# MLA attention phase: causal row-maximum path and the attention task stream reworked

A Trainium2 kernel in Tile, reviewed for correctness before it was run.

## The reference

~~~python
import math
import jax, jax.numpy as jnp
from jax import lax
import numpy as np
D_MODEL = 1024
BATCH = 1
SEQ = 2048
DEPTH = 1
PLE_DIM = 256
ROPE_THETA = 10000.0
RMS_EPS = 1e-6
Q_BLOCK = 128
D_MIX = D_MODEL
DIFF_WIDTH = D_MIX // 2
DIFF_HEADS = 4
DIFF_HD = DIFF_WIDTH // (2 * DIFF_HEADS)
MLA_WIDTH = D_MIX - DIFF_WIDTH
MLA_HEADS = 8
MLA_NOPE = 64
MLA_ROPE = 32
MLA_V = MLA_WIDTH // MLA_HEADS
MLA_Q_LORA = 384
MLA_KV_LORA = 128
SPLIT_SIZES = (DIFF_WIDTH, DIFF_WIDTH, DIFF_WIDTH, DIFF_WIDTH,
               MLA_Q_LORA, MLA_KV_LORA, MLA_ROPE, MLA_WIDTH)
D_IN = sum(SPLIT_SIZES)
kernel_name = "hymba_diffattn_mla_parallel_heads"
def rms_norm(x, g):
    xf = x.astype(jnp.float32)
    y = xf * lax.rsqrt(jnp.mean(xf * xf, axis=-1, keepdims=True) + RMS_EPS)
    return (y * g.astype(jnp.float32)).astype(x.dtype)
def rope(x, pos):
    d = x.shape[-1]
    inv = ROPE_THETA ** (-jnp.arange(0, d, 2, dtype=jnp.float32) / d)
    ang = pos.astype(jnp.float32)[..., None] * inv
    cos = jnp.cos(ang)[:, :, None, :]
    sin = jnp.sin(ang)[:, :, None, :]
    xf = x.astype(jnp.float32)
    x1, x2 = xf[..., : d // 2], xf[..., d // 2:]
    return jnp.concatenate([x1 * cos - x2 * sin, x2 * cos + x1 * sin], axis=-1).astype(x.dtype)
def to_blocks(t):
    b, s = t.shape[:2]
    return t.reshape(b, s // Q_BLOCK, Q_BLOCK, *t.shape[2:]).swapaxes(0, 1)
def from_blocks(t):
    nb, b, blk = t.shape[:3]
    return t.swapaxes(0, 1).reshape(b, nb * blk, *t.shape[3:])
def causal_probs(scores, start, seq):
    q_idx = start + jnp.arange(Q_BLOCK)
    k_idx = jnp.arange(seq)
    mask = k_idx[None, :] <= q_idx[:, None]
    return jax.nn.softmax(jnp.where(mask, scores, -jnp.inf), axis=-1)
def diff_attention(q, k, v, lam, pos):
    b, s, h, _, d = q.shape
    q = rope(q.reshape(b, s, 2 * h, d), pos).reshape(b, s, h, 2, d)
    k = rope(k.reshape(b, s, 2 * h, d), pos).reshape(b, s, h, 2, d)
    scale = d ** -0.5
    def block(args):
        qb, start = args
        sc = jnp.einsum('bqhmd,bkhmd->mbhqk', qb, k).astype(jnp.float32) * scale
        pr = causal_probs(sc, start, s)
        a = pr[0] - lam * pr[1]
        return jnp.einsum('bhqk,bkhe->bqhe', a.astype(v.dtype), v)
    starts = jnp.arange(s // Q_BLOCK) * Q_BLOCK
    return from_blocks(lax.map(block, (to_blocks(q), starts)))
def mla_attention(q_nope, q_rope, k_nope, k_rope, v):
    s = q_nope.shape[1]
    scale = (MLA_NOPE + MLA_ROPE) ** -0.5
    def block(args):
        qn, qr, start = args
        sc = (jnp.einsum('bqhd,bkhd->bhqk', qn, k_nope)
              + jnp.einsum('bqhr,bkr->bhqk', qr, k_rope)).astype(jnp.float32) * scale
        pr = causal_probs(sc, start, s)
        return jnp.einsum('bhqk,bkhd->bqhd', pr.astype(v.dtype), v)
    starts = jnp.arange(s // Q_BLOCK) * Q_BLOCK
    return from_blocks(lax.map(block, (to_blocks(q_nope), to_blocks(q_rope), starts)))
def setup_inputs(seed: int = 0) -> dict:
    key = jax.random.key(seed)
    ks = jax.random.split(key, 16)
    nrm = jax.random.normal
    f32 = jnp.float32
    x = nrm(ks[0], (BATCH, SEQ, D_MODEL), f32)
    p = nrm(ks[1], (DEPTH, BATCH, SEQ, PLE_DIM), f32)
    offset = jax.random.randint(ks[2], (BATCH, 1), 0, 1024, dtype=jnp.int32)
    positions = (offset + jnp.arange(SEQ, dtype=jnp.int32)[None, :]).astype(jnp.int32)
    norm_g = 1.0 + 0.02 * nrm(ks[3], (DEPTH, D_MODEL), f32)
    w_in = nrm(ks[4], (DEPTH, D_MODEL, D_IN), f32) * D_MODEL ** -0.5
    diff_lambda = 0.1 * nrm(ks[5], (DEPTH, 4, DIFF_HD), f32)
    diff_subln_g = 1.0 + 0.02 * nrm(ks[6], (DEPTH, 2 * DIFF_HD), f32)
    mla_q_norm_g = 1.0 + 0.02 * nrm(ks[7], (DEPTH, MLA_Q_LORA), f32)
    w_uq = nrm(ks[8], (DEPTH, MLA_Q_LORA, MLA_HEADS * (MLA_NOPE + MLA_ROPE)), f32) * MLA_Q_LORA ** -0.5
    mla_kv_norm_g = 1.0 + 0.02 * nrm(ks[9], (DEPTH, MLA_KV_LORA), f32)
    w_ukv = nrm(ks[10], (DEPTH, MLA_KV_LORA, MLA_HEADS * (MLA_NOPE + MLA_V)), f32) * MLA_KV_LORA ** -0.5
    w_out = nrm(ks[11], (DEPTH, D_MIX, D_MODEL), f32) * D_MIX ** -0.5
    w_ple = nrm(ks[12], (DEPTH, PLE_DIM, D_MODEL), f32) * PLE_DIM ** -0.5
    w_ple_gate = nrm(ks[13], (DEPTH, D_MODEL, D_MODEL), f32) * D_MODEL ** -0.5
    final_norm_g = 1.0 + 0.02 * nrm(ks[14], (D_MODEL,), f32)
    return {"x": x, "p": p, "positions": positions, "norm_g": norm_g, "w_in": w_in,
            "diff_lambda": diff_lambda, "diff_subln_g": diff_subln_g,
            "mla_q_norm_g": mla_q_norm_g, "w_uq": w_uq, "mla_kv_norm_g": mla_kv_norm_g,
            "w_ukv": w_ukv, "w_out": w_out, "w_ple": w_ple, "w_ple_gate": w_ple_gate,
            "final_norm_g": final_norm_g}
def reference(x, p, positions, norm_g, w_in, diff_lambda, diff_subln_g, mla_q_norm_g, w_uq,
              mla_kv_norm_g, w_ukv, w_out, w_ple, w_ple_gate, final_norm_g):
    b, s, _ = x.shape
    offsets = [int(o) for o in np.cumsum(SPLIT_SIZES)[:-1]]
    h = x
    for i in range(DEPTH):
        n = rms_norm(h, norm_g[i])
        proj = n @ w_in[i]
        dq, dk, dv, dgate, cq, ckv, kr, mgate = jnp.split(proj, offsets, axis=-1)
        lq1, lk1, lq2, lk2 = diff_lambda[i].astype(jnp.float32)
        lam_init = 0.8 - 0.6 * math.exp(-0.3 * i)
        lam = jnp.exp(jnp.sum(lq1 * lk1)) - jnp.exp(jnp.sum(lq2 * lk2)) + lam_init
        od = diff_attention(dq.reshape(b, s, DIFF_HEADS, 2, DIFF_HD),
                            dk.reshape(b, s, DIFF_HEADS, 2, DIFF_HD),
                            dv.reshape(b, s, DIFF_HEADS, 2 * DIFF_HD), lam, positions)
        od = rms_norm(od, diff_subln_g[i]) * (1.0 - lam_init)
        od = od.reshape(b, s, DIFF_WIDTH) * jax.nn.silu(dgate)
        q = (rms_norm(cq, mla_q_norm_g[i]) @ w_uq[i]).reshape(b, s, MLA_HEADS, MLA_NOPE + MLA_ROPE)
        q_nope = q[..., :MLA_NOPE]
        q_rope = rope(q[..., MLA_NOPE:], positions)
        kv = (rms_norm(ckv, mla_kv_norm_g[i]) @ w_ukv[i]).reshape(b, s, MLA_HEADS, MLA_NOPE + MLA_V)
        k_nope, v = kv[..., :MLA_NOPE], kv[..., MLA_NOPE:]
        k_rope = rope(kr[:, :, None, :], positions)[:, :, 0, :]
        om = mla_attention(q_nope, q_rope, k_nope, k_rope, v).reshape(b, s, MLA_WIDTH)
        om = om * jax.nn.silu(mgate)
        h = h + jnp.concatenate([od, om], axis=-1) @ w_out[i]
        h = h + (p[i] @ w_ple[i]) * jax.nn.sigmoid(h @ w_ple_gate[i])
    return rms_norm(h, final_norm_g)
_drawn_inputs = setup_inputs
def setup_inputs(seed=0):
    import zlib
    import numpy as np
    out = dict(_drawn_inputs(seed))
    spreads = {}
    factors = {'norm_g': 4.945,
     'diff_lambda': 3.1,
     'diff_subln_g': 8.0,
     'mla_q_norm_g': 8.0,
     'mla_kv_norm_g': 8.0,
     'final_norm_g': 2.873}
    for name, (base, spread) in spreads.items():
        noise = np.random.default_rng([zlib.crc32(name.encode()), seed]).standard_normal(out[name].shape)
        drawn = base * np.exp(spread * noise) if base else spread * noise
        out[name] = __import__('jax').numpy.asarray(drawn.astype(out[name].dtype))
    for name, factor in factors.items():
        out[name] = (out[name] * factor).astype(out[name].dtype)
    return out
~~~

## The kernel before

This version passed the check below.

Parts that the change does not touch are left out, as marked.

~~~python
from contextlib import ExitStack
import concourse.bass as bass
import concourse.tile as tile
from concourse import mybir
from concourse._compat import with_exitstack
F32 = mybir.dt.float32
F32R = mybir.dt.float32r
BF16 = mybir.dt.bfloat16
I32 = mybir.dt.int32
AF = mybir.ActivationFunctionType
ALU = mybir.AluOpType
AX = mybir.AxisListType
PSUM = bass.MemoryType.PSUM
DRAM = bass.MemoryType.DRAM
P = 128
S = 2048
D = 1024
KT = D // P
NB = S // P
NT = S // 512
EPS = 1e-6
LAM_INIT = 0.2
TWO_PI = 6.283185307179586
# ... lines 24 to 26 left out
MAGIC = 12582912.0
PI_LO = 3.1415925
MARGIN = 13
RHO = 0.95
SLACK = 0.8
QB = 2
HE = 6
WN = 6
PES = 4
PEL = (3,)
TAIL = 2
def merge(a, b):
    ta, tb = sum(c for c, _ in a) or 1, sum(c for c, _ in b) or 1
    i = j = 0
    fa = fb = 0.0
    while i < len(a) or j < len(b):
        if j >= len(b) or (i < len(a) and fa + a[i][0] / ta <= fb + b[j][0] / tb):
            fa += a[i][0] / ta
            a[i][1]()
            i += 1
        else:
            fb += b[j][0] / tb
            b[j][1]()
            j += 1
@with_exitstack
def tile_hymba(ctx, tc, a, out):
    nc = tc.nc
    V, A, G, T = nc.vector, nc.scalar, nc.gpsimd, nc.tensor
    dram = ctx.enter_context(tc.tile_pool(name="dram", bufs=1, space=DRAM))
    def scratch(name, shape, dt=F32):
        return dram.tile(shape, dt, name=name)
    dq_s = [[scratch(f"dq_s{m}{t}", [2, 4, P, 512]) for t in range(NT)] for m in range(2)]
    dv_s = [scratch(f"dv_s{t}", [512, 512]) for t in range(NT)]
    gate_s = [scratch(f"gate_s{b}", [P, D]) for b in range(NB)]
    tab_s = [scratch(f"tab_s{t}", [2, P, 512]) for t in range(NT)]
    rr_s = scratch("rr_s", [NB, P])
    kr_s = [scratch(f"kr_s{t}", [2, 32, 512]) for t in range(NT)]
    qr_s = [scratch(f"qr_s{t}", [2, 2, P, 512]) for t in range(NT)]
    zd_s = [scratch(f"zd_s{g}", [256, 512]) for g in range(NB // 2)]
    zm_s = [scratch(f"zm_s{t}", [512, 512]) for t in range(NT)]
    const = ctx.enter_context(tc.tile_pool(name="const", bufs=1))
    ident = const.tile([P, P], F32, name="ident")
    norm_g = const.tile([P, KT], F32, name="norm_g")
    nc.sync.dma_start(out=norm_g, in_=a["norm_g"])
    qg = const.tile([P, 3], F32, name="qg")
    kg = const.tile([P, 1], F32, name="kg")
    ident_b = const.tile([P, P], BF16, name="ident_b")
    mask_b = const.tile([P, P], BF16, name="mask_b")
    ones = const.tile([P, 1], F32, name="ones")
    V.memset(ones, 1.0)
    half = const.tile([P, NB], F32, name="half")
    V.memset(half, -0.5)
    hpi = const.tile([P, 1], F32, name="hpi")
    V.memset(hpi, TWO_PI / 4)
    r_all = const.tile([P, NB], F32, name="r_all")
    neglam = const.tile([P, 1], F32, name="neglam")
    sg = const.tile([P, P], F32, name="sg")
    def rsqrt_mean(dst, ss, n, w):
        V.tensor_scalar(dst, ss, scalar1=1.0 / n, scalar2=EPS, op0=ALU.mult, op1=ALU.add)
        G.tensor_tensor(dst, dst, half[:, :w], op=ALU.pow)
    def split_ps(hi, lo, ps):
        A.copy(hi, ps)
        V.tensor_sub(lo, ps, hi.bitcast(F32))
    xpool = ctx.enter_context(tc.tile_pool(name="xpool", bufs=6))
    upx = ctx.enter_context(ExitStack())
    with ExitStack() as c1:
        first = c1.enter_context(ExitStack())
        raw = first.enter_context(tc.tile_pool(name="p1raw", bufs=3))
        tab = first.enter_context(tc.tile_pool(name="p1t", bufs=1))
        sm = first.enter_context(tc.tile_pool(name="p1s", bufs=1))
        trig = c1.enter_context(tc.tile_pool(name="p1c", bufs=1, side="right"))
        cosn = trig.tile([P, NB, 16], F32, name="cosn")
        sinn = trig.tile([P, NB, 16], F32, name="sinn")
        wpool = c1.enter_context(tc.tile_pool(name="p1w", bufs=10, side="right"))
        ev = c1.enter_context(tc.tile_pool(name="p1ev", bufs=7, side="right"))
        ps = c1.enter_context(tc.tile_pool(name="p1ps", bufs=5, space=PSUM))
        pst = c1.enter_context(tc.tile_pool(name="p1pst", bufs=3, space=PSUM))
        xh = [None] * NT
        xl = [None] * NT
        sq = [None] * NT
        def load_x(t, k):
            if k == 0:
                tg = dict(tag="big") if t < 3 else dict(tag="vbig", bufs=2)
                xh[t] = xpool.tile([P, KT, 512], F32R, name=f"xh{t}", **tg)
                xl[t] = xpool.tile([P, KT, 512], F32R, name=f"xl{t}", **tg)
            xr = (raw if t > 0 else ev).tile([P, 512], F32, name="xr", tag="raw" if t > 0 else "e")
            nc.sync.dma_start(out=xr, in_=a["xT"][k * P:(k + 1) * P, t * 512:(t + 1) * 512])
            A.mul(xh[t][:, k], xr, norm_g[:, k:k + 1])
            if k == 0:
                sq[t] = tab.tile([P, 512], F32, name="sq", tag="sq")
                A.activation(sq[t], xr, AF.Square)
            else:
                s1 = ev.tile([P, 512], F32, name="s1", tag="e")
# ... lines 120 to 123 left out
        def load_w(c0, w, also=None):
            hs, ls_ = [], []
            for k in range(KT):
                if also is not None:
                    load_x(also, k)
                wr = raw.tile([P, 512], F32, name="wr", tag="raw")
                nc.sync.dma_start(out=wr[:, :w], in_=a["w_in"][k * P:(k + 1) * P, c0:c0 + w])
                h = wpool.tile([P, 512], F32R, name="wh", tag="wh")
                l = wpool.tile([P, 512], F32R, name="wl", tag="wl")
                V.tensor_copy(h[:, :w], wr[:, :w])
                V.tensor_sub(l[:, :w], wr[:, :w], h[:, :w].bitcast(F32))
                hs.append(h)
                ls_.append(l)
            return hs, ls_
        def mm_s(b, wh, wl, w):
            t, o = b // 4, (b % 4) * P
            pt = ps.tile([P, 512], F32, name="ps")
            for k in range(KT):
# ... lines 142 to 144 left out
                T.matmul(pt[:, :w], lhsT=l, rhs=wh[k][:, :w], start=False, stop=(k == KT - 1))
            return pt
        def norms(t):
            pn = pst.tile([P, 512], F32, name="pn", tag="tp")
            for j in range(4):
                T.matmul(pn[:, j:j + 1], lhsT=sq[t][:, j * P:(j + 1) * P], rhs=ones, start=True, stop=True)
            rt = r_all[:, 4 * t:4 * t + 4]
            rsqrt_mean(rt, pn[:, 0:4], D, 4)
        inv = sm.tile([P, 2], F32, name="inv", bufs=1)
        inv16 = sm.tile([P, 16], F32, name="inv16", bufs=1)
        pin = sm.tile([P, NB], I32, name="pin", bufs=1)
        pf = sm.tile([P, NB], F32, name="pf", bufs=1)
        def sincos(ang, cos, sin, shape):
            n = tab.tile(shape, F32, name="sc_n", tag="te", bufs=7)
            r = tab.tile(shape, F32, name="sc_r", tag="te", bufs=7)
# ... lines 160 to 168 left out
        def tables():
            mraw = ev.tile([P, P], F32, name="mraw", tag="e")
            nc.sync.dma_start(out=mraw, in_=a["c_mask"])
            V.tensor_copy(mask_b, mraw)
            ld = ev.tile([P, 4, 64], F32, name="ld", tag="e")
            nc.sync.dma_start(out=ld, in_=a["diff_lambda"].partition_broadcast(P))
            lp = ev.tile([P, 2, 64], F32, name="lp", tag="e")
            V.tensor_mul(lp, ld[:, 0::2, :], ld[:, 1::2, :])
            ls = sm.tile([P, 2], F32, name="ls", bufs=1)
# ... lines 178 to 181 left out
            rtp = pst.tile([P, 512], F32, name="rtp", tag="tp")
            T.transpose(rtp[:NB, :P], r_all, ident)
            rT = ev.tile([NB, P], F32, name="rT", tag="e")
# ... lines 185 to 187 left out
            for c in range(S // 256):
                sl = slice(c * 256, (c + 1) * 256)
                pi = tab.tile([P, 256], I32, name="pi", tag="te", bufs=7)
                nc.sync.dma_start(out=pi, in_=a["pos_row"][sl].partition_broadcast(P))
                rb = tab.tile([P, 256], F32, name="rb", tag="te", bufs=7)
                nc.sync.dma_start(out=rb, in_=rr_s[2 * c:2 * c + 2, :].rearrange("b p -> (b p)").partition_broadcast(P))
                ang = tab.tile([P, 256], F32, name="ang", tag="te", bufs=7)
                V.tensor_copy(ang, pi)
                V.tensor_scalar_mul(ang, ang, inv[:, 0:1])
                tcos = tab.tile([P, 256], F32, name="tcos", tag="te", bufs=7)
                tsin = tab.tile([P, 256], F32, name="tsin", tag="te", bufs=7)
# ... lines 199 to 207 left out
            angn = tab.tile([P, NB, 16], F32, name="angn", tag="te", bufs=7)
# ... lines 209 to 211 left out
        warm = sm.tile([P, 1], F32, name="warm", bufs=1)
# ... lines 213 to 218 left out
        def gate_evac(b, pt, c0, w, g0):
            gt = ev.tile([P, 512], F32, name="gt", tag="e")
# ... lines 221 to 235 left out
        for b in range(NB):
            pt = mm_s(b, *wg, 512)
            vt = ev.tile([P, 512], F32, name="vt", tag="e")
            A.mul(vt, pt, r_all[:, b:b + 1])
            nc.sync.dma_start(out=dv_s[b // 4][(b % 4) * P:(b % 4 + 1) * P, :], in_=vt)
        for m in range(2):
            wg, wn = wn, (load_w(512, 512) if m == 0 else load_w(2560, 272))
            for t in range(NT):
                tcos = tab.tile([P, 512], F32, name="tcos2", tag="tc")
                tsin = tab.tile([P, 512], F32, name="tsin2", tag="ts")
                nc.sync.dma_start(out=tcos, in_=tab_s[t][0])
                nc.sync.dma_start(out=tsin, in_=tab_s[t][1])
                for g in range(4):
                    pt = ps.tile([P, 512], F32, name="ps")
# ... lines 250 to 254 left out
                    t1 = ev.tile([P, 512], F32, name="t1", tag="e")
                    t2 = ev.tile([P, 512], F32, name="t2", tag="e")
# ... lines 257 to 261 left out
                    th = ev.tile([P, 512], F32R, name="th", tag="e")
                    tl = ev.tile([P, 512], F32R, name="tl", tag="e")
# ... lines 264 to 268 left out
        krn = [tab.tile([P, 8, 32], F32, name="krn", tag="te", bufs=7) for _ in range(2)]
        for b in range(NB):
            pt = mm_s(b, *wg, 272)
            gate_evac(b, pt, 32, 240, 512)
            kx = tab.tile([P, 32], F32, name="kx", tag="kx", bufs=2)
            A.mul(kx, pt[:, 0:32], r_all[:, b:b + 1])
            kt2 = tab.tile([P, 32], F32, name="kt2", tag="kt2", bufs=2)
# ... lines 276 to 282 left out
        def k_turn(t):
            tp = pst.tile([P, 512], F32, name="tpk", tag="tp")
            for j in range(4):
                T.transpose(tp[:32, j * P:(j + 1) * P], krn[t // 2][:, t % 2 * 4 + j], ident)
            kh = ev.tile([32, 512], F32R, name="krh", tag="e")
            kl = ev.tile([32, 512], F32R, name="krl", tag="e")
# ... lines 289 to 296 left out
        urt = [[wpool.tile([P, 2, 256], F32R, name="ur", tag=tg) for _ in range(2)] for tg in ("wh", "wl")]
        urh, url = ([x[k // 2][:, k % 2] for k in range(3)] for x in urt)
        for k in range(3):
            wr = raw.tile([P, 512], F32, name="wr2", tag="raw")
# ... lines 301 to 305 left out
        upw = upx.enter_context(tc.tile_pool(name="p2w", bufs=1, reuse_waits="tile"))
        uqh = upw.tile([P, 3, 512], F32R, name="uqh")
        uql = upw.tile([P, 3, 512], F32R, name="uql")
        uk = [[upw.tile([P, 512], F32R, name=f"uk{v}{i}") for i in range(2)] for v in range(2)]
        def load_up(src, g, hi, lo):
            wst = ev.tile([P, 512], F32, name="wst", tag="e")
# ... lines 312 to 316 left out
        for k in range(3):
            load_up(a["w_uq"][k * P:(k + 1) * P, 0:512], qg[:, k:k + 1], uqh[:, k], uql[:, k])
        cT = [None] * NT
        cxs, qns = {}, {}
        def latent(b):
            pt = mm_s(b, *wn, 512)
            cx = cxs[b] = ev.tile([P, 512], F32, name="cx", tag="e")
            A.mul(cx, pt, r_all[:, b:b + 1])
            s2 = ev.tile([P, 2], F32, name="s2", tag="s2", bufs=4)
            A.activation(pt[:, :384], cx[:, :384], AF.Square, accum_out=s2[:, 0:1])
            A.activation(pt[:, 384:], cx[:, 384:], AF.Square, accum_out=s2[:, 1:2])
            V.tensor_scalar(s2[:, 0:1], s2[:, 0:1], scalar1=1.0 / 384, scalar2=EPS, op0=ALU.mult, op1=ALU.add)
            V.tensor_scalar(s2[:, 1:2], s2[:, 1:2], scalar1=1.0 / 128, scalar2=EPS, op0=ALU.mult, op1=ALU.add)
            G.tensor_tensor(s2, s2, half[:, :2], op=ALU.pow)
            V.tensor_scalar_mul(cx[:, :384], cx[:, :384], s2[:, 0:1])
            V.tensor_scalar_mul(cx[:, 384:], cx[:, 384:], s2[:, 1:2])
        def turn(b):
            t, cx = b // 4, cxs[b]
            if b % 4 == 0:
                cT[t] = xpool.tile([P, 2, 4, 512], F32R, name=f"cT{t}", tag="big")
            tp = pst.tile([P, 4, P], F32, name="tpc", tag="tp")
            for j in range(4):
                T.transpose(tp[:, j], cx[:, j * P:(j + 1) * P], ident)
            o = (b % 4) * P
            split_ps(cT[t][:, 0, :, o:o + P], cT[t][:, 1, :, o:o + P], tp)
        def q_rotary(b):
            t, j = b // 4, b % 4
            pt = ps.tile([P, 512], F32, name="ps")
# ... lines 345 to 350 left out
            qn = ev.tile([P, 256], F32, name="qn", tag="e")
# ... lines 352 to 354 left out
            qt2 = ev.tile([P, 8, 32], F32, name="qt2", tag="e")
# ... lines 356 to 362 left out
        def q_turn(b):
            t, j, qn = b // 4, b % 4, qns.pop(b)
            tp = pst.tile([P, 2, P], F32, name="tpq", tag="tp")
            for hf in range(2):
                T.transpose(tp[:, hf], qn[:, hf * P:(hf + 1) * P], ident)
            qh = ev.tile([P, 2, P], F32R, name="qrh", tag="e")
            ql = ev.tile([P, 2, P], F32R, name="qrl", tag="e")
            split_ps(qh, ql, tp)
            for i, x in enumerate((qh, ql)):
                nc.sync.dma_start(out=qr_s[t][i, :, :, j * P:(j + 1) * P].rearrange("f p s -> p f s"), in_=x.bitcast(F32))
        turned, fresh = 0, []
        for b in range(NB + 3):
            n = min(b, NB, max(0, 2 * (b - 3)))
            if b < NB:
                latent(b)
# ... lines 378 to 386 left out
    def load_head(h):
        ts = list(range(NT)) if h % 2 == 0 else list(reversed(range(NT)))
        hd = heads[h] = {}
        def begin():
            for t in ts:
                tg = dict(tag="vbig", bufs=2) if h % 2 == 1 and t >= 2 else dict(tag="big")
                hd[t] = xpool.tile([P, 7, 512], F32R, name="hd", **tg)
        def one(t, m, i):
            for j in range(2 + i * 2):
                nc.sync.dma_start(out=hd[t][64 * (j % 2):64 * (j % 2) + 64, 3 * m + i + j // 2].bitcast(F32),
                                  in_=dq_s[i][t][j // 2 if i == 1 else j, h, m * 64:(m + 1) * 64, :])
        def val(t):
            nc.sync.dma_start(out=hd[t][:, 6].bitcast(F32).rearrange("p (j d) -> p j d", d=P),
                              in_=dv_s[t][:, h * P:(h + 1) * P].rearrange("(j p) d -> p j d", p=P))
        tasks = [(0, begin)] + [(0.5, lambda t=t, m=m, i=i: one(t, m, i)) for m in range(2) for i in range(2) for t in ts]
        return tasks + [(0.1, lambda t=t: val(t)) for t in ts]
    SC_M = 96.0 ** -0.5
    with ExitStack() as c2:
        wp = c2.enter_context(tc.tile_pool(name="p2k", bufs=1, reuse_waits="tile"))
        sb = c2.enter_context(tc.tile_pool(name="p2s", bufs=2, reuse_waits="tile"))
        ps_m = c2.enter_context(tc.tile_pool(name="p2psm", bufs=2, space=PSUM, reuse_waits="tile"))
        ps_s = c2.enter_context(tc.tile_pool(name="p2pss", bufs=4, space=PSUM, reuse_waits="tile"))
        ps_o = c2.enter_context(tc.tile_pool(name="p2pso", bufs=1, space=PSUM, reuse_waits="tile"))
        kall = [xpool.tile([P, 2, NT, 512], F32R, name=f"kall{e}", tag="big") for e in range(2)]
        vall = [xpool.tile([P, 2, 4, 4, 130], F32R, name=f"vall{e}", tag="vbig", bufs=2) for e in range(2)]
        KH = [[kall[e][:, 0, t] for t in range(NT)] for e in range(2)]
        KL = [[kall[e][:, 1, t] for t in range(NT)] for e in range(2)]
        kalt = wp.tile([P, 2, 512], F32R, name="kalt")
        vt = [vall[t // 2][:, t % 2] for t in range(NT)]
        for e in range(2):
            V.memset(vall[e][:, :, :, :, 128:130].bitcast(F32), 1.0)
        for t in range(NT):
            for e in range(2):
                V.memset(KH[e][t][96:97, :].bitcast(F32), 1.0)
# ... lines 421 to 423 left out
        for i in range(2):
            nc.sync.dma_start(out=kalt[64:96, i].bitcast(F32), in_=kr_s[0][i])
        def keys_of(pr, e, c):
            if e == 1 and c == 0 and pr % 2 == 1:
                return kalt[:, 0], kalt[:, 1]
            return KH[e][c], KL[e][c]
        s3 = c2.enter_context(tc.tile_pool(name="p2s3", bufs=5, reuse_waits="tile"))
        QH = {}
        QL = {}
        sel = wp.tile([P, 65], F32, name="sel")
        V.memset(sel[:, 0:64], 0.0)
        V.memset(sel[:, 64:65], 1.0)
        selh = wp.tile([P, 65], F32R, name="selh")
        V.tensor_copy(selh, sel)
        def prep(pr, t):
            n0 = pr * P
            tasks = []
            def keys():
                pk = ps_m.tile([P, 512], F32, name="pk", tag="m")
                ch, cl = cT[t][:, 0, 3], cT[t][:, 1, 3]
                wh, wl = (x[:, n0:n0 + P] for x in uk[0])
                T.matmul(pk, lhsT=wh, rhs=ch, start=True, stop=False)
                T.matmul(pk, lhsT=wh, rhs=cl, start=False, stop=False)
                T.matmul(pk, lhsT=wl, rhs=ch, start=False, stop=True)
                for e in range(2):
                    kh, kl = keys_of(pr, e, t)
                    split_ps(kh[0:64], kl[0:64], pk[64 * e:64 * e + 64])
            def queries():
                pq = ps_m.tile([P, 512], F32, name="pq", tag="m")
# ... lines 453 to 457 left out
                for e in range(2):
                    qh = sb.tile([P, 512], F32R, name="QH", tag=f"QH{e}", bufs=QB)
                    ql = sb.tile([P, 512], F32R, name="QL", tag=f"QL{e}", bufs=QB)
                    QH[pr, t, e], QL[pr, t, e] = qh, ql
                    split_ps(qh[0:64], ql[0:64], pq[64 * e:64 * e + 64])
                    h = 2 * pr + e
                    hf, r0 = h // 4, (h % 4) * 32
                    nc.sync.dma_start(out=qh[64:96].bitcast(F32), in_=qr_s[t][0, hf, r0:r0 + 32])
                    nc.sync.dma_start(out=ql[64:96].bitcast(F32), in_=qr_s[t][1, hf, r0:r0 + 32])
            def values(j):
                pv = ps_m.tile([P, 512], F32, name="pv", tag="m")
                ch, cl = cT[t][:, 0, 3, j * P:(j + 1) * P], cT[t][:, 1, 3, j * P:(j + 1) * P]
                wh, wl = (x[:, n0:n0 + 256] for x in uk[1])
                T.matmul(pv[:, :256], lhsT=ch, rhs=wh, start=True, stop=False)
                T.matmul(pv[:, :256], lhsT=ch, rhs=wl, start=False, stop=False)
                T.matmul(pv[:, :256], lhsT=cl, rhs=wh, start=False, stop=True)
                pvv = pv[:, :256].rearrange("p (h d) -> p h d", d=64)
                split_ps(vt[t][:, j, :, 64:128], vt[t][:, j, :, 0:64], pvv)
            box = {}
            def rmax(e, j, c):
                if (e, j, c) == (e, 0, 0):
                    box[e] = sb.tile([P, 4, 4], F32, name="mx", tag="mx")
                q = QH[pr, t, e][0:96, j * P:(j + 1) * P]
                w = 512 if c < t else (j + 1) * P
                pm = ps_m.tile([P, 512], F32, name="pm", tag="m")
                T.matmul(pm[:, :w], lhsT=q, rhs=keys_of(pr, e, c)[0][0:96, :w], start=True, stop=(c < t))
                if c == t:
                    T.matmul(pm[:, w - P:w], lhsT=ident_b, rhs=mask_b, start=False, stop=True)
                V.reduce_max(box[e][:, j, c:c + 1], pm[:, :w], axis=AX.X)
            def row(e):
                m4 = sb.tile([P, 4], F32, name="m4", tag="m4")
                if t > 0:
                    V.reduce_max(m4, box[e][:, :, :t + 1], axis=AX.X)
                else:
                    V.tensor_copy(m4, box[e][:, :, 0])
                prow = ps_m.tile([P, 512], F32, name="prow", tag="m")
                for j in range(4):
                    T.transpose(prow[0:1, j * P:(j + 1) * P], m4[:, j:j + 1], ident)
                A.mul(QH[pr, t, e][96:97, :], prow[0:1, :], -1.0)
            val = [(0.33, 0.35, lambda j=j: values(j)) for j in range(4)] if pr % 2 == 0 else []
            maxes = [[(0.23, 0.6 if c < t else 0.2 + 0.1 * j, lambda e=e, j=j, c=c: rmax(e, j, c)) for j in range(4)
                      for c in range(t + 1)] + [(0.45, 0.1, lambda e=e: row(e))] for e in range(2)]
            return [(1.95, 1.3, queries), (0.65, 1.3, keys)], val, maxes
        def attend(pr, t):
            tasks = [[], []]
            n = 4 * (t + 1)
            box = {}
            def scores(e, kc):
                qh, ql = QH[pr, t, e], QL[pr, t, e]
                pt = ps_s.tile([P, 512], F32, name="pst")
                ph = s3.tile([P, 512], F32R, name="ph", tag="ph")
                pl = s3.tile([P, 512], F32R, name="pl", tag="pl")
                box[e, kc] = ph, pl
                c, j = kc // 4, kc % 4
                o = j * P if c == t else 0
                kh, kl = (x[:, j * P:(j + 1) * P] for x in keys_of(pr, e, c))
                T.matmul(pt[:, o:], lhsT=kh[0:97], rhs=qh[0:97, o:], start=True, stop=False)
                T.matmul(pt[:, o:], lhsT=kh[0:96], rhs=ql[0:96, o:], start=False, stop=False)
                T.matmul(pt[:, o:], lhsT=kl[0:96], rhs=qh[0:96, o:], start=False, stop=(c < t))
                if c == t:
                    T.matmul(pt[:, o:o + P], lhsT=mask_b, rhs=ident_b, start=False, stop=True)
                A.activation(ph[:, o:], pt[:, o:], AF.Exp, scale=SC_M)
                A.activation(pt[:, o:], pt[:, o:], AF.Exp, scale=SC_M)
                V.tensor_sub(pl[:, o:], pt[:, o:], ph[:, o:].bitcast(F32))
                if kc == 0:
                    box[e] = sb.tile([P, 512], F32, name="acc", tag="acc")
                    if t == 0:
                        V.tensor_copy(box[e], ph.bitcast(F32))
                elif kc == 1 and t > 0:
                    G.tensor_add(box[e], box[e, 0][0].bitcast(F32), ph.bitcast(F32))
                elif not by_pe(kc):
                    eng = V if (pr, t) == (3, 3) and kc % TAIL == TAIL - 1 else G
                    eng.tensor_add(box[e][:, o:], ph[:, o:].bitcast(F32), box[e][:, o:])
            def by_pe(kc):
                return kc >= 2 and kc < 4 * t and kc % PES in PEL
            def av(e, kc):
                if kc == 0:
                    box["o", e] = (ps_o.tile([P, 512], F32, name="po", tag="po"),
                                   ps_o.tile([P, 512], F32, name="po2", tag="po2"))
                po, po2 = box["o", e]
                ph, pl = box[e, kc]
                c, j = kc // 4, kc % 4
                o = j * P if c == t else 0
                vv = vt[c][:, j, 2 * (pr % 2) + e]
                T.matmul(po[:, o:], lhsT=vv[:, 0:128], rhs=ph[:, o:], start=(kc == 0), stop=(kc == n - 1))
                T.matmul(po2[:65, o:], lhsT=vv[:, 64:129], rhs=pl[:, o:], start=(kc == 0), stop=False)
                if by_pe(kc):
                    T.matmul(po2[:65, o:], lhsT=selh, rhs=ph[:, o:], start=False, stop=False)
            def finish(e):
                po, po2 = box["o", e]
                T.matmul(po2[:65], lhsT=sel, rhs=box[e], start=False, stop=True)
                ot = sb.tile([P, 512], F32, name="ot", tag="ot", bufs=1)
                A.copy(ot[:65], po2[:65])
                V.tensor_add(ot[0:64], po[0:64], ot[0:64])
                V.tensor_add(ot[0:64], po[64:128], ot[0:64])
                pz = ps_o.tile([P, 4, P], F32, name="pz", tag="po2")
                for j in range(4):
                    T.transpose(pz[:, j, 0:65], ot[0:65, j * P:(j + 1) * P], ident[0:65, 0:65])
                rs = sb.tile([P, 4, 1], F32, name="rs", tag="rs")
                V.reciprocal(rs, pz[:, :, 64:65])
                zt = sb.tile([P, 4, 64], F32, name="zt", tag="zt", bufs=1)
                V.tensor_mul(zt, pz[:, :, 0:64], rs.broadcast_to([P, 4, 64]))
                h0 = (2 * pr + e) * 64
                nc.sync.dma_start(out=zm_s[t][:, h0:h0 + 64].rearrange("(j p) d -> p j d", p=P), in_=zt)
            LAG = 3
            for e in range(2):
                for kc in range(n + LAG):
                    w = 1 if kc // 4 < t else 1 - (kc % 4) / 4
                    if kc < n:
                        tasks[e].append((0.65 * w, 0.6 * w, lambda e=e, kc=kc: scores(e, kc)))
                    if kc >= LAG:
                        tasks[e].append((0.43 * w, 0, lambda e=e, kc=kc: av(e, kc - LAG)))
                tasks[e].append((1.2, 1.7, lambda e=e: finish(e)))
            return tasks
        steps = [(pr, t) for pr in range(4) for t in range(NT)]
        main, side, start = [], [], {}
        for i, (pr, t) in enumerate(steps):
            head, val, maxes = prep(pr, t)
            late = (pr, t) == (2, 0)
            first = head + maxes[0] + ([] if late else val)
            second = (val if late else []) + maxes[1]
            side += [(2 * i, 2 * i - 1 if t == 0 else max(2 * (i - t), 2 * (i - QB + 1)), x) for x in first]
            side += [(2 * i + 1, 2 * (i - t), x) for x in second]
            for e, tasks in enumerate(attend(pr, t)):
                start[2 * i + e] = len(main)
                main += tasks
        place = [0] * len(side)
        n, slack = len(side) - 1, 0.0
        for p in reversed(range(len(main))):
            pe, dve, _ = main[p]
            slack = min(slack + RHO * pe - dve, SLACK)
            while n >= 0 and slack > 0 and start[side[n][0]] - MARGIN >= p:
                pe, dve, _ = side[n][2]
                slack += RHO * pe - dve
                place[n] = max(p, start[max(0, side[n][1])])
                n -= 1
        for n in range(1, len(side)):
            place[n] = max(place[n], place[n - 1])
        tail = load_head(0)
        a0 = start[2 * len(steps) - 2]
        todo = [(p, 0, x[2][2]) for p, x in zip(place, side)] + [(p, 2, x[2]) for p, x in enumerate(main)]
        todo += [(a0 + (len(main) - a0) * j // len(tail), 3, x[1]) for j, x in enumerate(tail)]
        for _, _, f in sorted(todo, key=lambda x: x[:2]):
            f()
    upx.close()
    def mix(b, zg, gt):
        t, o = b // 4, (b % 4) * P
        nc.sync.dma_start(out=zg[:, 0:512], in_=zd_s[b // 2][b % 2 * P:(b % 2 + 1) * P, :])
        nc.sync.dma_start(out=zg[:, 512:1024], in_=zm_s[t][o:o + P, :])
        nc.sync.dma_start(out=gt, in_=gate_s[b])
        for g in range(2):
            G.tensor_mul(zg[:, g * 512:(g + 1) * 512], zg[:, g * 512:(g + 1) * 512], gt[:, g * 512:(g + 1) * 512])
    SC_D = 64.0 ** -0.5
    with ExitStack() as c3:
        sm = c3.enter_context(tc.tile_pool(name="p3m", bufs=4, reuse_waits="tile"))
        sb = c3.enter_context(tc.tile_pool(name="p3s", bufs=2, reuse_waits="tile"))
        s3 = c3.enter_context(tc.tile_pool(name="p3s3", bufs=3, reuse_waits="tile"))
        pp = c3.enter_context(tc.tile_pool(name="p3p", bufs=1, reuse_waits="tile"))
        ps_s = c3.enter_context(tc.tile_pool(name="p3pss", bufs=3, space=PSUM, reuse_waits="tile"))
        ps_t = c3.enter_context(tc.tile_pool(name="p3pst", bufs=1, space=PSUM, reuse_waits="tile"))
        ps_o = c3.enter_context(tc.tile_pool(name="p3pso", bufs=1, space=PSUM, reuse_waits="tile"))
# ... lines 619 to 621 left out
        def load_out():
            tasks = []
            def piece(n):
                k, c = n // 4, n % 4
                if n % 8 == 0:
                    wt[k // 2] = xpool.tile([P, 2, 2, D], F32R, name="wo", tag="big")
                w = wt[k // 2]
                sl = slice(c * 256, (c + 1) * 256)
                ws = sb.tile([P, 256], F32, name="ws", tag="ws", bufs=3)
                nc.sync.dma_start(out=ws, in_=a["w_out"][k * P:(k + 1) * P, sl])
                A.copy(w[:, k % 2, 0, sl], ws)
                V.tensor_sub(w[:, k % 2, 1, sl], ws, w[:, k % 2, 0, sl].bitcast(F32))
            return [(0.3, lambda n=n: piece(n)) for n in range(4 * KT)]
        probs = {}
        def block(h, b):
            tasks = []
            t, j = b // 4, b % 4
            n = (b + 1) * P
            nu = (n + 1023) // 1024
            st = {}
            def unit(m, u):
                hd = heads[h]
                if m == 0 and u == 0:
                    st["s"] = sm.tile([P, 2, 2], F32, name="ssum", tag="ssum", bufs=4)
                if u == 0:
                    st[m] = pp.tile([P, S], F32, name="pb", tag=f"pb{m}", bufs=(6 if m == 0 else 2))
                    st["x", m] = sm.tile([P, 2], F32, name="mxd", tag="mxd", bufs=4)
                pu = ps_s.tile([P, 1024], F32, name="pu")
                st["u", m, u] = pu
                w = min(1024, n - u * 1024)
                for c in range((w + 511) // 512):
# ... lines 653 to 656 left out
                    q = hd[t][:, 3 * m, j * P:(j + 1) * P]
                    T.matmul(o, lhsT=q, rhs=hd[kc][:, 3 * m + 1, :cw], start=True, stop=False)
                    T.matmul(o, lhsT=q, rhs=hd[kc][:, 3 * m + 2, :cw], start=False, stop=not last)
                    if last:
                        T.matmul(o[:, cw - P:cw], lhsT=ident_b, rhs=mask_b, start=False, stop=True)
                V.reduce_max(st["x", m][:, u:u + 1], pu[:, :w], axis=AX.X)
            def expo(m):
                mx, ssum = st["x", m], st["s"]
                nm = sm.tile([P, 1], F32, name="nm", tag="nm", bufs=4)
                if nu == 2:
                    V.tensor_scalar(nm, mx[:, 0:1], scalar1=mx[:, 1:2], scalar2=-SC_D, op0=ALU.max, op1=ALU.mult)
                else:
                    V.tensor_scalar_mul(nm, mx[:, 0:1], -SC_D)
                for u in range(nu):
# ... lines 671 to 675 left out
            def combine():
                ssum = st["s"]
                rc = sm.tile([P, 2], F32, name="rc", tag="rc", bufs=8)
                V.reciprocal(rc, ssum[:, :, 0])
                cc = sm.tile([P, 1], F32, name="cc", tag="cc", bufs=4)
# ... lines 681 to 692 left out
        def weigh(h, g):
# ... lines 694 to 696 left out
            def turn(u):
                if u == 0:
                    st["po"] = ps_o.tile([P, 256], F32, name="pod")
                    st["p"] = [probs[h, 2 * g + j] for j in range(2)]
                tp = ps_t.tile([P, 2, 256], F32, name="tpa", tag="tpa")
                ah = s3.tile([P, 2, 256], F32, name="ah", tag="ah")
# ... lines 703 to 710 left out
                else:
                    A.copy(ah[:, 0], tp[:, 0])
                    A.copy(ah[:, 1, P:], tp[:, 1, P:])
            def mul(u):
                for i in range(2):
                    kc = 2 * u + i
# ... lines 717 to 720 left out
            def finish():
                ot = sb.tile([P, 256], F32, name="otd", tag="otd", bufs=1)
                A.copy(ot, st["po"])
                pz = ps_t.tile([P, 2, 256], F32, name="pzd", tag="tpa")[:, 0]
                s4 = sb.tile([P, 2], F32, name="s4", tag="s4")
                junk = sb.tile([P, P], F32, name="junkd", tag="junkd", bufs=1)
                for j in range(2):
                    T.transpose(pz[:, j * P:(j + 1) * P], ot[:, j * P:(j + 1) * P], ident)
                zo = sb.tile([P, 256], F32, name="zo", tag="zo", bufs=1)
# ... lines 730 to 733 left out
                zt = sb.tile([P, 2, P], F32, name="ztd", tag="ztd", bufs=1)
# ... lines 735 to 748 left out
        LEAD = 3
# ... lines 750 to 752 left out
        for i, (h, g) in enumerate(order):
# ... lines 754 to 760 left out
            if i == len(order) - 2:
                mixed = xpool.tile([P, 2, D], F32, name="mixed", tag="vbig", bufs=2)
# ... lines 763 to 767 left out
    with ExitStack() as c4:
        rg = c4.enter_context(tc.tile_pool(name="p4g", bufs=2, reuse_waits="tile"))
        sb = c4.enter_context(tc.tile_pool(name="p4s", bufs=2, reuse_waits="tile"))
        rp = c4.enter_context(tc.tile_pool(name="p4r", bufs=1, reuse_waits="tile"))
        wp = c4.enter_context(tc.tile_pool(name="p4w", bufs=1, reuse_waits="tile"))
        ps = c4.enter_context(tc.tile_pool(name="p4ps", bufs=3, space=PSUM, reuse_waits="tile"))
        pst = c4.enter_context(tc.tile_pool(name="p4pst", bufs=2, space=PSUM, reuse_waits="tile"))
        wo = [[wt[k // 2][:, k % 2, i] for k in range(KT)] for i in range(2)]
        turned = xpool.tile([P, 2, KT, P], F32R, name="turned", tag="vbig", bufs=2)
        wg, wl = [[], []], [[], []]
        for k in range(KT):
            if k % 2 == 0:
                tg = dict(tag="vbig", bufs=2) if k >= 4 else dict(tag="big")
                w = xpool.tile([P, 2, 2, D], F32R, name="wg", **tg)
            for i in range(2):
                wg[i].append(w[:, k % 2, i])
        for i in range(2):
            for k in range(2):
                wl[i].append(wp.tile([P, D], F32R, name=f"wl{i}{k}"))
        def load_split(hi, lo, src, kts):
            for k in range(kts):
                wr = rg.tile([P, D], F32, name="wr4", tag="sg4")
# ... lines 790 to 793 left out
        fg = wp.tile([P, D], F32, name="fg")
        def transpose_split(src, nm, bufs, to=None):
            hi, lo = to or [rp.tile([P, KT, P], F32R, name=nm + x, tag=nm + x, bufs=bufs) for x in "hl"]
            for g in range(2):
                tp = pst.tile([P, 4, P], F32, name="tp4", tag="tp4")
# ... lines 799 to 811 left out
        def load_mix(b):
            if b == NB - 1:
                zg = mixed[:, 0]
            else:
                zg = sb.tile([P, D], F32, name="zg", tag="zg")
                mix(b, zg, sb.tile([P, D], F32, name="gt4", tag="gt4", bufs=1))
            xr = sb.tile([P, D], F32, name="xr4", tag="xr4")
            nc.sync.dma_start(out=xr, in_=a["x"][b * P:(b + 1) * P, :])
            pr = sb.tile([P, 2, P], F32, name="pr4", tag="pr4", bufs=1)
            nc.sync.dma_start(out=pr, in_=a["pT"][:, b * P:(b + 1) * P].rearrange("(k p) s -> p k s", p=P))
            ph = rp.tile([P, 2, P], F32R, name="ph4", tag="ph4")
            pl = rp.tile([P, 2, P], F32R, name="pl4", tag="pl4")
# ... lines 824 to 831 left out
        for b in reversed(range(NB)):
# ... lines 833 to 835 left out
            p1 = ps.tile([P, D], F32, name="p1", tag="p4")
# ... lines 837 to 842 left out
            p3 = ps.tile([P, D], F32, name="p3", tag="p4")
            product(p3, ph, pl, *wl, 2)
            hh, hl = transpose_split(xr, "ht4", 1)
            p2 = ps.tile([P, D], F32, name="p2", tag="p4")
            parts = 2 if b > 0 else 4
            product(p2, hh, hl, *wg, KT, parts)
            sg4 = rg.tile([P, D], F32, name="sg4", tag="sg4")
            s4 = sb.tile([P, 4], F32, name="s44", tag="s44")
# ... lines 851 to 864 left out
def kernel(x, p, positions, norm_g, w_in, diff_lambda, diff_subln_g, mla_q_norm_g, w_uq,
# ... lines 866 to 901 left out
    aps = {k[3:]: nc.dram_tensor(k, v.shape, mybir.dt.from_np(v.dtype), kind="ExternalInput").ap()
           for k, v in arrays.items()}
    o = nc.dram_tensor("out", (S, D), F32, kind="ExternalOutput").ap()
# ... lines 905 to 909 left out
~~~

## The change

The change takes work off the tensor and scalar engines in the MLA phase. The causal mask for the row maximum is now added and reduced in one vector instruction. The negated maxima reach row 96 of each `QH` tile through a small DRAM scratch instead of four transposes and a scalar copy. The 32 per-head attention runs become one software-pipelined stream: the next run's scores start while the previous run drains, the finish splits into `gather` and a delayed `store`, and the PSUM banks are dealt out anew.

~~~diff
--- before.py
+++ after.py
@@ -61,8 +61,9 @@
     tab_s = [scratch(f"tab_s{t}", [2, P, 512]) for t in range(NT)]
     rr_s = scratch("rr_s", [NB, P])
     kr_s = [scratch(f"kr_s{t}", [2, 32, 512]) for t in range(NT)]
     qr_s = [scratch(f"qr_s{t}", [2, 2, P, 512]) for t in range(NT)]
+    mr_s = [[scratch(f"mr_s{t}{h}", [512]) for h in range(8)] for t in range(NT)]
     zd_s = [scratch(f"zd_s{g}", [256, 512]) for g in range(NB // 2)]
     zm_s = [scratch(f"zm_s{t}", [512, 512]) for t in range(NT)]
     const = ctx.enter_context(tc.tile_pool(name="const", bufs=1))
     ident = const.tile([P, P], F32, name="ident")
@@ -404,15 +405,18 @@
     with ExitStack() as c2:
         wp = c2.enter_context(tc.tile_pool(name="p2k", bufs=1, reuse_waits="tile"))
         sb = c2.enter_context(tc.tile_pool(name="p2s", bufs=2, reuse_waits="tile"))
         ps_m = c2.enter_context(tc.tile_pool(name="p2psm", bufs=2, space=PSUM, reuse_waits="tile"))
-        ps_s = c2.enter_context(tc.tile_pool(name="p2pss", bufs=4, space=PSUM, reuse_waits="tile"))
+        ps_s = c2.enter_context(tc.tile_pool(name="p2pss", bufs=3, space=PSUM, reuse_waits="tile"))
         ps_o = c2.enter_context(tc.tile_pool(name="p2pso", bufs=1, space=PSUM, reuse_waits="tile"))
         kall = [xpool.tile([P, 2, NT, 512], F32R, name=f"kall{e}", tag="big") for e in range(2)]
         vall = [xpool.tile([P, 2, 4, 4, 130], F32R, name=f"vall{e}", tag="vbig", bufs=2) for e in range(2)]
         KH = [[kall[e][:, 0, t] for t in range(NT)] for e in range(2)]
         KL = [[kall[e][:, 1, t] for t in range(NT)] for e in range(2)]
         kalt = wp.tile([P, 2, 512], F32R, name="kalt")
+        mrow = wp.tile([P, 512], F32, name="mrow")
+        V.memset(mrow[:, :384], 0.0)
+        nc.sync.dma_start(out=mrow[:, 384:], in_=a["c_mask"])
         vt = [vall[t // 2][:, t % 2] for t in range(NT)]
         for e in range(2):
             V.memset(vall[e][:, :, :, :, 128:130].bitcast(F32), 1.0)
         for t in range(NT):
@@ -479,38 +483,46 @@
                     box[e] = sb.tile([P, 4, 4], F32, name="mx", tag="mx")
                 q = QH[pr, t, e][0:96, j * P:(j + 1) * P]
                 w = 512 if c < t else (j + 1) * P
                 pm = ps_m.tile([P, 512], F32, name="pm", tag="m")
-                T.matmul(pm[:, :w], lhsT=q, rhs=keys_of(pr, e, c)[0][0:96, :w], start=True, stop=(c < t))
-                if c == t:
-                    T.matmul(pm[:, w - P:w], lhsT=ident_b, rhs=mask_b, start=False, stop=True)
-                V.reduce_max(box[e][:, j, c:c + 1], pm[:, :w], axis=AX.X)
+                T.matmul(pm[:, :w], lhsT=q, rhs=keys_of(pr, e, c)[0][0:96, :w], start=True, stop=True)
+                if c < t:
+                    V.reduce_max(box[e][:, j, c:c + 1], pm, axis=AX.X)
+                else:
+                    V.tensor_tensor_reduce(out=pm[:, :w], in0=pm[:, :w], in1=mrow[:, 512 - w:], scale=1.0,
+                                           scalar=-3.0e38, op0=ALU.add, op1=ALU.max,
+                                           accum_out=box[e][:, j, c:c + 1])
             def row(e):
-                m4 = sb.tile([P, 4], F32, name="m4", tag="m4")
+                m4, mr = box[e][:, :, 0], sb.tile([P, 4], F32R, name="mr", tag="mr", bufs=4)
                 if t > 0:
+                    m4 = sb.tile([P, 4], F32, name="m4", tag="m4")
                     V.reduce_max(m4, box[e][:, :, :t + 1], axis=AX.X)
-                else:
-                    V.tensor_copy(m4, box[e][:, :, 0])
-                prow = ps_m.tile([P, 512], F32, name="prow", tag="m")
-                for j in range(4):
-                    T.transpose(prow[0:1, j * P:(j + 1) * P], m4[:, j:j + 1], ident)
-                A.mul(QH[pr, t, e][96:97, :], prow[0:1, :], -1.0)
+                V.tensor_scalar_mul(mr, m4, -1.0)
+                row_s = mr_s[t][2 * pr + e]
+                nc.sync.dma_start(out=row_s.rearrange("(j p) -> p j", p=P), in_=mr.bitcast(F32))
+                nc.sync.dma_start(out=QH[pr, t, e][96:97, :].bitcast(F32),
+                                  in_=row_s.rearrange("(o n) -> o n", o=1))
             val = [(0.33, 0.35, lambda j=j: values(j)) for j in range(4)] if pr % 2 == 0 else []
             maxes = [[(0.23, 0.6 if c < t else 0.2 + 0.1 * j, lambda e=e, j=j, c=c: rmax(e, j, c)) for j in range(4)
                       for c in range(t + 1)] + [(0.45, 0.1, lambda e=e: row(e))] for e in range(2)]
             return [(1.95, 1.3, queries), (0.65, 1.3, keys)], val, maxes
-        def attend(pr, t):
-            tasks = [[], []]
-            n = 4 * (t + 1)
-            box = {}
-            def scores(e, kc):
+        class Run:
+            def __init__(self, pr, t, e):
+                self.pr, self.t, self.e, self.n = pr, t, e, 4 * (t + 1)
+                self.p = {}
+            def by_pe(self, kc):
+                return kc >= 2 and kc < 4 * self.t and kc % PES in PEL
+            def where(self, kc):
+                c, j = kc // 4, kc % 4
+                return c, j, j * P if c == self.t else 0
+            def scores(self, kc):
+                pr, t, e = self.pr, self.t, self.e
                 qh, ql = QH[pr, t, e], QL[pr, t, e]
                 pt = ps_s.tile([P, 512], F32, name="pst")
                 ph = s3.tile([P, 512], F32R, name="ph", tag="ph")
                 pl = s3.tile([P, 512], F32R, name="pl", tag="pl")
-                box[e, kc] = ph, pl
-                c, j = kc // 4, kc % 4
-                o = j * P if c == t else 0
+                self.p[kc] = ph, pl
+                c, j, o = self.where(kc)
                 kh, kl = (x[:, j * P:(j + 1) * P] for x in keys_of(pr, e, c))
                 T.matmul(pt[:, o:], lhsT=kh[0:97], rhs=qh[0:97, o:], start=True, stop=False)
                 T.matmul(pt[:, o:], lhsT=kh[0:96], rhs=ql[0:96, o:], start=False, stop=False)
                 T.matmul(pt[:, o:], lhsT=kl[0:96], rhs=qh[0:96, o:], start=False, stop=(c < t))
@@ -519,69 +531,75 @@
                 A.activation(ph[:, o:], pt[:, o:], AF.Exp, scale=SC_M)
                 A.activation(pt[:, o:], pt[:, o:], AF.Exp, scale=SC_M)
                 V.tensor_sub(pl[:, o:], pt[:, o:], ph[:, o:].bitcast(F32))
                 if kc == 0:
-                    box[e] = sb.tile([P, 512], F32, name="acc", tag="acc")
+                    self.acc = sb.tile([P, 512], F32, name="acc", tag="acc")
                     if t == 0:
-                        V.tensor_copy(box[e], ph.bitcast(F32))
+                        V.tensor_copy(self.acc, ph.bitcast(F32))
                 elif kc == 1 and t > 0:
-                    G.tensor_add(box[e], box[e, 0][0].bitcast(F32), ph.bitcast(F32))
-                elif not by_pe(kc):
+                    G.tensor_add(self.acc, self.p[0][0].bitcast(F32), ph.bitcast(F32))
+                elif not self.by_pe(kc):
                     eng = V if (pr, t) == (3, 3) and kc % TAIL == TAIL - 1 else G
-                    eng.tensor_add(box[e][:, o:], ph[:, o:].bitcast(F32), box[e][:, o:])
-            def by_pe(kc):
-                return kc >= 2 and kc < 4 * t and kc % PES in PEL
-            def av(e, kc):
+                    eng.tensor_add(self.acc[:, o:], ph[:, o:].bitcast(F32), self.acc[:, o:])
+            def av(self, kc):
                 if kc == 0:
-                    box["o", e] = (ps_o.tile([P, 512], F32, name="po", tag="po"),
-                                   ps_o.tile([P, 512], F32, name="po2", tag="po2"))
-                po, po2 = box["o", e]
-                ph, pl = box[e, kc]
-                c, j = kc // 4, kc % 4
-                o = j * P if c == t else 0
-                vv = vt[c][:, j, 2 * (pr % 2) + e]
-                T.matmul(po[:, o:], lhsT=vv[:, 0:128], rhs=ph[:, o:], start=(kc == 0), stop=(kc == n - 1))
-                T.matmul(po2[:65, o:], lhsT=vv[:, 64:129], rhs=pl[:, o:], start=(kc == 0), stop=False)
-                if by_pe(kc):
-                    T.matmul(po2[:65, o:], lhsT=selh, rhs=ph[:, o:], start=False, stop=False)
-            def finish(e):
-                po, po2 = box["o", e]
-                T.matmul(po2[:65], lhsT=sel, rhs=box[e], start=False, stop=True)
-                ot = sb.tile([P, 512], F32, name="ot", tag="ot", bufs=1)
-                A.copy(ot[:65], po2[:65])
-                V.tensor_add(ot[0:64], po[0:64], ot[0:64])
-                V.tensor_add(ot[0:64], po[64:128], ot[0:64])
-                pz = ps_o.tile([P, 4, P], F32, name="pz", tag="po2")
+                    self.po = ps_o.tile([P, 512], F32, name="po", tag="po", bufs=2)
+                    self.po2 = ps_o.tile([P, 512], F32, name="po2", tag="po2")
+                ph, pl = self.p.pop(kc)
+                c, j, o = self.where(kc)
+                vv = vt[c][:, j, 2 * (self.pr % 2) + self.e]
+                T.matmul(self.po[:, o:], lhsT=vv[:, 0:128], rhs=ph[:, o:], start=(kc == 0), stop=(kc == self.n - 1))
+                T.matmul(self.po2[:65, o:], lhsT=vv[:, 64:129], rhs=pl[:, o:], start=(kc == 0), stop=False)
+                if self.by_pe(kc):
+                    T.matmul(self.po2[:65, o:], lhsT=selh, rhs=ph[:, o:], start=False, stop=False)
+            def gather(self):
+                T.matmul(self.po2[:65], lhsT=sel, rhs=self.acc, start=False, stop=True)
+                ot = self.ot = sb.tile([P, 512], F32, name="ot", tag="ot", bufs=1)
+                A.copy(ot[:65], self.po2[:65])
+                V.tensor_add(ot[0:64], self.po[0:64], ot[0:64])
+                V.tensor_add(ot[0:64], self.po[64:128], ot[0:64])
+            def store(self):
+                pz = ps_m.tile([P, 4, P], F32, name="pz", tag="m")
                 for j in range(4):
-                    T.transpose(pz[:, j, 0:65], ot[0:65, j * P:(j + 1) * P], ident[0:65, 0:65])
+                    T.transpose(pz[:, j, 0:65], self.ot[0:65, j * P:(j + 1) * P], ident[0:65, 0:65])
                 rs = sb.tile([P, 4, 1], F32, name="rs", tag="rs")
                 V.reciprocal(rs, pz[:, :, 64:65])
                 zt = sb.tile([P, 4, 64], F32, name="zt", tag="zt", bufs=1)
                 V.tensor_mul(zt, pz[:, :, 0:64], rs.broadcast_to([P, 4, 64]))
-                h0 = (2 * pr + e) * 64
-                nc.sync.dma_start(out=zm_s[t][:, h0:h0 + 64].rearrange("(j p) d -> p j d", p=P), in_=zt)
-            LAG = 3
-            for e in range(2):
-                for kc in range(n + LAG):
-                    w = 1 if kc // 4 < t else 1 - (kc % 4) / 4
-                    if kc < n:
-                        tasks[e].append((0.65 * w, 0.6 * w, lambda e=e, kc=kc: scores(e, kc)))
-                    if kc >= LAG:
-                        tasks[e].append((0.43 * w, 0, lambda e=e, kc=kc: av(e, kc - LAG)))
-                tasks[e].append((1.2, 1.7, lambda e=e: finish(e)))
-            return tasks
+                h0 = (2 * self.pr + self.e) * 64
+                nc.sync.dma_start(out=zm_s[self.t][:, h0:h0 + 64].rearrange("(j p) d -> p j d", p=P), in_=zt)
+        def stream(runs):
+            LAG, DROP = 3, 3
+            seq = [(r, kc) for r in runs for kc in range(r.n)]
+            main, start, late = [], [], {}
+            for i in range(len(seq) + LAG + DROP):
+                if i < len(seq):
+                    r, kc = seq[i]
+                    w = 1 - r.where(kc)[2] / 512
+                    if kc == 0:
+                        start.append(len(main))
+                    main.append((0.7 * w, 0.6 * w, lambda r=r, kc=kc: r.scores(kc)))
+                if LAG <= i < len(seq) + LAG:
+                    r, kc = seq[i - LAG]
+                    w = 1 - r.where(kc)[2] / 512
+                    main.append((0.47 * w, 0, lambda r=r, kc=kc: r.av(kc)))
+                    if kc == r.n - 1:
+                        main.append((0.9, 1.4, r.gather))
+                        late[i + DROP] = r
+                if i in late:
+                    main.append((0.4, 0.6, late[i].store))
+            assert len(late) == len(runs)
+            return main, start
         steps = [(pr, t) for pr in range(4) for t in range(NT)]
-        main, side, start = [], [], {}
+        main, start = stream([Run(pr, t, e) for pr, t in steps for e in range(2)])
+        side = []
         for i, (pr, t) in enumerate(steps):
             head, val, maxes = prep(pr, t)
             late = (pr, t) == (2, 0)
             first = head + maxes[0] + ([] if late else val)
             second = (val if late else []) + maxes[1]
             side += [(2 * i, 2 * i - 1 if t == 0 else max(2 * (i - t), 2 * (i - QB + 1)), x) for x in first]
             side += [(2 * i + 1, 2 * (i - t), x) for x in second]
-            for e, tasks in enumerate(attend(pr, t)):
-                start[2 * i + e] = len(main)
-                main += tasks
         place = [0] * len(side)
         n, slack = len(side) - 1, 0.0
         for p in reversed(range(len(main))):
             pe, dve, _ = main[p]
~~~

## The check

The check is the build for the chip, then a run in the instruction-level simulator with its race detector on. The run must end, and the outputs must be finite and agree with the reference within bounds. The ways it can end:

A. it passes
B. a data race: two accesses to the same memory (SBUF, PSUM or DRAM) that nothing orders, a PSUM bank conflict among them
C. a semaphore race: a wait that different increments can meet, or an increment or clear that is not ordered with a wait and can change what the wait sees
D. deadlock or hang: instructions wait on each other for ever, whether the build finds the cycle, the simulator stops, or the run times out
E. NaN or inf turns up in an output or on the way
F. wrong values: finite, but they differ from the reference by more than the check allows
G. a read of memory that was never written or still holds another tile's data, or an access out of bounds
H. the build refuses the kernel: no space, an operand or instruction that the hardware rules do not allow, or a check of the builder such as low-precision accumulation
I. the chip stops the program with an error

## The review, before the run

**PSUM budget.** `ps_m` has 2 banks, `ps_s` now 3, `po` 2 and `po2` 1, which makes 8. `pz` is [P,4,P] fp32, one 2 KiB bank, so it fits tag `m`.

**SBUF budget.** The constants take about 1.9 KB, `xpool` 131,584 B (6×16,384 + 2×16,640) and the up-projection weights 20,480 B. The old `wp` takes about 4.7 KB, `sb` about 23.8 KB and `s3` 20,480 B, for a total near 202,900 B. `mrow` adds 2,048 B and `mr` about 128 B, giving about 205,100 B. The Trainium skill's SBUF page leaves about 208 KiB (212,992 B), so this fits.

**Slot order in the stream.** Scores run at step i, `av` at i+3 and `store` three steps after `gather`.
- `ph`/`pl`: four are live at most, against 5 slots. Tile i+5 is first written after `av(i)`.
- `acc`: run r ends in `gather`, two steps after run r+1 starts. Run r+2 starts at least four steps after r+1, so 2 slots suffice.
- `po2`, one slot: `A.copy(ot[:65], self.po2[:65])` is issued before the next run's first `av`.
- `ot`, one slot: the shortest run has n=4, so the next `gather` comes at g+4 and this `store` at g+3.
- Tag `m`: every tile is filled and emptied inside one task, `pz` included.
- `self.p.pop(kc)` happens three steps after the scores; the only later reader, `self.p[0][0]`, runs at kc=1.
- The last `store` lands at `len(seq)+LAG+DROP-1`, inside the loop range.

**Meaning of `start[k]`.** Three `av` calls of the previous run now come after `start[k]`, so each side task's lower bound needs rechecking.
- `QH`, `KH` and `kalt` are read only by scores and `rmax`, and all scores of earlier runs have been emitted by then.
- `vt` is read by `av`. The late `values` of (2,0) land at `start[16]`, ahead of `av` kc=13..15 of run (1,3,1). Those read `vt[3]`; the task writes `vt[0]`. The values for t=1, 2 and 3 land a step or more later and are safe too.
- Run (2,0,0) still spans 9 tasks. The deadline `start[17]-13` falls before `start[16]`, so the placement clamps to `start[16]`, ahead of the first use.

**Placement leftovers.** Unplaced side tasks get position 0, which would be unsafe for step 2 and later. The new costs leave about 115 units of main slack against about 83 of side cost. Only step 0 and step 1 work falls to position 0; its lower bound is 0 and it needs two `QH` slots, which exist.

**Row maximum.** `mrow[:, 512 - w:]` has width w with the mask in its last 128 columns, matching the old `pm[:, w-P:w]`. All of it is written. Only one input is in PSUM and the output is fp32, as the Trainium skill's PSUM page requires. The diagonal is unmasked, so the seed -3.0e38 never wins. For t=0 only column 0 of `mx` is read, and it is fully written.

**Row transport.** `row_s[j*128+p] = mr[p,j]` agrees with query column `j*P+p`. `mr` is rounded to F32R by the vector write, and both transfers use fp32 views, so no DMA cast occurs. Each (t, head) has its own scratch, so no scratch is reused. The two DMAs are ordered by the tracked dependency through `row_s`, and the scores read `qh[0:97]` after the second. Partition 96 does not overlap the other `QH` writes.

**Numerics.** Unmasked scores gain an exact zero. The same rounded maximum enters numerator and denominator. `gather` and `store` do the same arithmetic as the old `finish`.

**Least trusted place.** `row_s.rearrange("(j p) -> p j", p=P)` is the place to doubt. It is a one-dimensional DRAM tile written with a last-dimension step of 128, the only such DMA visible. The Trainium skill's DMA page says this becomes one descriptor per element: 512 in all, far below the limit, so slow but legal. A builder check could still object, or could object to the operands of `tensor_tensor_reduce`. No visible line shows either refusal.

Chances: A 0.72, B 0.03, C 0.01, D 0.05, E 0.01, F 0.05, G 0.02, H 0.10, I 0.01.

Forecast: A.

## The result

The version passed the check. It also gave the right result on a Trainium2 chip.

## Which parts matter

Each of these was run through the same check:

- the change without its part at lines 483 to 496 (from `T.matmul(pm[:, :w], lhsT=q, rhs=keys_of(pr, e, c)[0][0:96, :w], start=`) of the kernel before: passed the check

## Why

One of the two parts is shown to hold alone. The run without the part at lines 483 to 496 passed, so the new stream works with the old mask matmul and transposed row. The row-maximum part without the new stream is not run. The slips below are also not run.

**Banks.** Tag `m` has 2 banks, `ps_s` has 3, `po` has 2 and `po2` has 1, which makes 8. Leaving `ps_s` at `bufs=4` would ask for 9, and the Trainium skill's PSUM page gives 8 per partition.

**`pz` in tag `m`.** Suppose `pz` had stayed in tag `po2`, which has one slot. In code order, the next run's first `av` takes `po2` one step after `gather`, `store` writes `pz` two steps later, and the next `gather` comes after that. `pz` would wait for the next run's `po2`. That slot is freed by the next `A.copy(ot[:65], self.po2[:65])`, which waits for the single `ot` slot. This run's transposes free `ot`, and they write `pz`, so the circle closes. `pz = ps_m.tile([P, 4, P], F32, name="pz", tag="m")` breaks it.

**`DROP`.** `LAG, DROP = 3, 3` puts `store` three steps after `gather`. The next `gather` is at least four steps away, because the shortest run has `n` = 4. With `DROP` = 4 and a next run of `n` = 4, `store` would be written after a `gather` that reuses `ot`.

**Loop end.** With L entries in `seq`, the last `gather` is at step L+2 and its `store` at L+5, the last trip of `range(len(seq) + LAG + DROP)`. Dropping `DROP` from the range would lose that store and leave part of `zm_s` unwritten. The assertion would not notice, since it counts entries in `late`, not stores emitted.

**`acc`.** Run r's `gather` is two steps after run r+1 starts. Run r+2 starts at least four steps after run r+1 does, so two slots are enough.

**Mask.** `in1=mrow[:, 512 - w:]` ends on the 128 mask columns for every `w`. The old `lhsT=ident_b, rhs=mask_b` added a bf16 copy of the same matrix in the same orientation. With `mrow[:, :w]` only `w` = 512 would be masked. A maximum taken over future keys can then exceed every allowed score. With the norm gains multiplied by 8, early rows could underflow to a zero sum.

**Row transport.** `row_s.rearrange("(j p) -> p j", p=P)` sends `mr[p, j]` to element j·128+p, the query column that `q` used. A `(p j)` order would give queries another query's maximum. The second DMA reads what the first wrote. The Trainium skill's DMA page says that a shared queue does not order such a pair and a completion wait does. `row_s` is a pool tile, so Tile places that wait, and the race detector reported nothing.

**Not settled.** The row maximum cancels between numerator and denominator, so a pass shows it safe rather than exact. No timing is shown, so the gain is unknown. The full list of side-task positions is not printed either.

## On a chip

The result reports right output on a Trainium2 chip, so this version's values are confirmed there; speed is not shown. A simulator pass alone would leave open whether the chip keeps the order the simulator enforces, for instance the DRAM write and read of `row_s`, which by the Trainium skill's DMA page only a completion wait orders.

## The review in hindsight

The forecast was right. It was decided by counting slots against steps, "the next `gather` comes at g+4 and this `store` at g+3", and by matching `row_s[j*128+p] = mr[p,j]` to the query column.

Two side steps were weaker than they read. "The values for t=1, 2 and 3 land a step or more later" is not what the bound says for t=1. For (2,1), i is 9, and `max(2 * (i - t), 2 * (i - QB + 1))` is 16, the same bound as the late values of (2,0). It is safe because those tasks write `vt[1]`, while the pending `av` calls read `vt[3]`.

The comparison of "about 115 units" of slack with "about 83" of cost ignores `slack = min(slack + RHO * pe - dve, SLACK)`, which throws away slack above 0.8. Totals therefore do not prove that only early tasks fall to position 0. The passing run shows that the placement it got is safe; the sum does not.

The place given least trust, the strided write of `row_s`, was accepted by the build and gave right values.

## What to carry to other kernels

When a task stream is pipelined across runs, count for each tag the step at which a tile is first written and the step of its last reader, using the shortest run. A tile moved to a later task may need another tag, because its old slot may now belong to the next run.

When a value goes through DRAM between two DMAs, match the element order on both sides and find the completion wait. By the Trainium skill's DMA page, sharing a queue does not order them.
